# A change to a kernel

A Trainium2 kernel in raw Bass for eight cores. Each change is traced through the code before it is run; then its result is given, and at the end why.

## The reference

~~~python
import jax, jax.numpy as jnp
from jax import lax
import numpy as np
D_MODEL = 1024
BATCH = 4
SEQ = 4096
DEPTH = 2
PLE_DIM = 256
POOL_WINDOWS = (2, 4, 8, 16)
N_POOL_GROUPS = 4
POOL_WIDTH = D_MODEL
POOL_GROUP_DIM = POOL_WIDTH // N_POOL_GROUPS
SGU_WIDTH = D_MODEL
SGU_CHUNK = 128
SGU_GROUPS = 8
SGU_GROUP_DIM = SGU_WIDTH // SGU_GROUPS
N_BRANCH = 2
IN_WIDTH = POOL_WIDTH + 2 * SGU_WIDTH + N_BRANCH * D_MODEL
D_FF = 4 * D_MODEL
EPS = 1e-6
kernel_name = "hybrid_pool_sgu_gated_block"
def rmsnorm(x, g):
    xf = x.astype(jnp.float32)
    y = xf * lax.rsqrt(jnp.mean(xf * xf, axis=-1, keepdims=True) + EPS)
    return (y * g.astype(jnp.float32)).astype(x.dtype)
def layernorm(x, g, b):
    xf = x.astype(jnp.float32)
    mu = jnp.mean(xf, axis=-1, keepdims=True)
    xc = xf - mu
    y = xc * lax.rsqrt(jnp.mean(xc * xc, axis=-1, keepdims=True) + EPS)
    return (y * g.astype(jnp.float32) + b.astype(jnp.float32)).astype(x.dtype)
def pool_mixer(z, pool_w, pool_scale):
    B, S, _ = z.shape
    zf = z.astype(jnp.float32).reshape(B, S, N_POOL_GROUPS, POOL_GROUP_DIM)
    c = jnp.cumsum(zf, axis=1)
    t = jnp.arange(S)
    outs = []
    for gi, w in enumerate(POOL_WINDOWS):
        cg = c[:, :, gi]
        lagged = jnp.pad(cg, ((0, 0), (w, 0), (0, 0)))[:, :S]
        cnt = jnp.minimum(t + 1, w).astype(jnp.float32)[None, :, None]
        outs.append((cg - lagged) / cnt)
    pooled = (jnp.stack(outs, axis=2) - zf).astype(z.dtype)
    mixed = jnp.einsum('bsgc,gcd->bsgd', pooled, pool_w)
    return mixed.reshape(B, S, POOL_WIDTH) * pool_scale
def sgu_mixer(u, v, ln_g, ln_b, w_s, b_s):
    B, S, _ = v.shape
    n_chunks = S // SGU_CHUNK
    vn = layernorm(v, ln_g, ln_b).reshape(B, n_chunks, SGU_CHUNK, SGU_GROUPS, SGU_GROUP_DIM)
    causal = jnp.tril(jnp.ones((SGU_CHUNK, SGU_CHUNK), dtype=bool))
    ws = jnp.where(causal[None], w_s, jnp.zeros_like(w_s))
    mixed = jnp.einsum('hts,bcshd->bcthd', ws, vn) + b_s.T[None, None, :, :, None]
    return u * mixed.reshape(B, S, SGU_WIDTH)
def setup_inputs(seed: int = 0) -> dict:
    key = jax.random.key(seed)
    ks = jax.random.split(key, 24)
    def nrm(k, shape, scale):
        return jax.random.normal(k, shape, jnp.float32) * scale
    def gain(k, shape):
        return 1.0 + 0.05 * jax.random.normal(k, shape, jnp.float32)
    L, D = DEPTH, D_MODEL
    return {
        "x": nrm(ks[0], (BATCH, SEQ, D), 1.0),
        "p": nrm(ks[1], (DEPTH, BATCH, SEQ, PLE_DIM), 1.0),
        "pre_mix_g": gain(ks[2], (L, D)),
        "w_in": nrm(ks[3], (L, D, IN_WIDTH), D ** -0.5),
        "b_in": nrm(ks[4], (L, IN_WIDTH), 0.02),
        "pool_w": nrm(ks[5], (L, N_POOL_GROUPS, POOL_GROUP_DIM, POOL_GROUP_DIM), POOL_GROUP_DIM ** -0.5),
        "pool_scale": gain(ks[6], (L, POOL_WIDTH)),
        "sgu_ln_g": gain(ks[7], (L, SGU_WIDTH)),
        "sgu_ln_b": nrm(ks[8], (L, SGU_WIDTH), 0.02),
        "sgu_w_s": nrm(ks[9], (L, SGU_GROUPS, SGU_CHUNK, SGU_CHUNK), SGU_CHUNK ** -0.5),
        "sgu_b_s": 1.0 + 0.1 * jax.random.normal(ks[10], (L, SGU_GROUPS, SGU_CHUNK), jnp.float32),
        "w_pa": nrm(ks[11], (L, POOL_WIDTH, D), POOL_WIDTH ** -0.5),
        "w_pb": nrm(ks[12], (L, SGU_WIDTH, D), SGU_WIDTH ** -0.5),
        "w_o": nrm(ks[13], (L, D, D), D ** -0.5),
        "post_mix_g": gain(ks[14], (L, D)),
        "pre_ffn_g": gain(ks[15], (L, D)),
        "w_ff1": nrm(ks[16], (L, D, D_FF), D ** -0.5),
        "w_ff2": nrm(ks[17], (L, D_FF, D), D_FF ** -0.5),
        "post_ffn_g": gain(ks[18], (L, D)),
        "w_ple_gate": nrm(ks[19], (L, D, D), D ** -0.5),
        "w_ple_proj": nrm(ks[20], (L, PLE_DIM, D), PLE_DIM ** -0.5),
        "post_ple_g": gain(ks[21], (L, D)),
    }
def reference(x, p, pre_mix_g, w_in, b_in, pool_w, pool_scale, sgu_ln_g, sgu_ln_b, sgu_w_s,
              sgu_b_s, w_pa, w_pb, w_o, post_mix_g, pre_ffn_g, w_ff1, w_ff2, post_ffn_g,
              w_ple_gate, w_ple_proj, post_ple_g):
    B, S, D = x.shape
    for i in range(DEPTH):
        h = rmsnorm(x, pre_mix_g[i])
        proj = h @ w_in[i] + b_in[i]
        z = proj[..., :POOL_WIDTH]
        uv = jax.nn.gelu(proj[..., POOL_WIDTH:POOL_WIDTH + 2 * SGU_WIDTH])
        gates = jax.nn.sigmoid(proj[..., POOL_WIDTH + 2 * SGU_WIDTH:]).reshape(B, S, N_BRANCH, D)
        u, v = uv[..., :SGU_WIDTH], uv[..., SGU_WIDTH:]
        ya = pool_mixer(z, pool_w[i], pool_scale[i]) @ w_pa[i]
        yb = sgu_mixer(u, v, sgu_ln_g[i], sgu_ln_b[i], sgu_w_s[i], sgu_b_s[i]) @ w_pb[i]
        merged = gates[:, :, 0] * ya + gates[:, :, 1] * yb
        x = x + rmsnorm(merged @ w_o[i], post_mix_g[i])
        h = rmsnorm(x, pre_ffn_g[i])
        f = jnp.square(jax.nn.relu(h @ w_ff1[i])) @ w_ff2[i]
        x = x + rmsnorm(f, post_ffn_g[i])
        gate = jax.nn.sigmoid(x @ w_ple_gate[i])
        e = p[i] @ w_ple_proj[i]
        x = x + rmsnorm(gate * e, post_ple_g[i])
    return x
~~~

## The kernel

This version passes the check below. Parts that the changes do not touch are left out, as marked.

~~~python
import numpy as np
import concourse.bass as bass
import concourse.mybir as mybir
from contextlib import ExitStack
from concourse.bass_utils import run_bass_kernel_spmd
F32 = mybir.dt.float32
BF16 = mybir.dt.bfloat16
AF = mybir.ActivationFunctionType
ALU = mybir.AluOpType
D = 1024
L = 2
NCORES = 8
OWN = 2048
HALO = 128
NTOK = OWN + HALO
TT = 512
NTILE = 4
OWN0 = 32
COLS = OWN0 + TT
EPS = 1e-6
NBLK = 36
# ... lines 22 to 32 stand in the diff
    def __init__(self, const=False):
        self.w = None
        self.rs = []
        self.const = const
class Op:
    __slots__ = ("i", "eng", "fns", "ns", "deps", "sem", "inc", "table", "nominal", "late", "tok", "users",
                 "left", "ready", "end")
    def __init__(self, i, eng, fns, ns, deps, sem, inc, table, nominal, late):
        self.i, self.eng, self.fns, self.ns, self.deps = i, eng, fns, ns, deps
        self.sem, self.inc, self.table, self.nominal, self.late = sem, inc, table, nominal, late
# ... lines 43 to 45 left out
        self.ready = 0.0
        self.end = 0.0
class Prog:
    ENG = ("pe", "act", "dve", "pool", "sp")
# ... lines 50 to 55 left out
    def add_sem(self, key, handle):
        self.semh[key] = handle
    def _record(self, eng, fns, ns, reads, writes, sem, inc, table=None, late=0.0):
# ... lines 59 to 66 left out
        op = Op(len(self.ops), eng, fns, ns, deps, sem, inc, table, self.clock, late)
# ... lines 68 to 77 left out
    def op(self, eng, ns, fn, reads=(), writes=(), table=None, late=0.0):
        return self._record(eng, [fn], ns, reads, writes, eng, 1, table, late)
    def group(self, fns, ns, reads=(), writes=()):
        return self._record("pe", fns, ns, reads, writes, "pe", 1)
    def dma(self, eng, sem, fn, ns, reads=(), writes=()):
        return self._record(eng, [fn], ns, reads, writes, sem, 16)
    def _schedule(self):
        order = {k: [] for k in self.ENG}
# ... lines 86 to 88 left out
        for o in self.ops:
            o.left = len(o.deps)
            o.ready = 0.0
            for d in o.deps:
                d.users.append(o)
            if o.eng not in self.FREE:
# ... lines 95 to 101 stand in the diff
        while left:
            best = None
            for k in self.ENG:
                if k in self.FREE:
# ... lines 106 to 115 stand in the diff
                            x += 2500.0
                        if key is None or (x, o.i) < key:
                            pick, key = o, (x, o.i)
# ... lines 119 to 133 left out
            if k in self.FREE:
                pools[k].remove(o)
                dur = o.ns
                if o.table is not None and o.table != table:
# ... lines 138 to 143 stand in the diff
            else:
                head[k] += 1
                free[k] = t + 100.0
# ... lines 147 to 155 left out
    def build(self, final_eng, final):
        order = self._schedule()
# ... lines 158 to 162 left out
        for k in self.ENG:
            seen = {}
            q = self.q[k]
            for o in order[k]:
# ... lines 167 to 169 left out
                q.append(lambda e, fn=o.fns[-1], s=s, n=o.inc: fn(e).then_inc(s, n))
            if k == final_eng:
                self._waits(k, final, seen, q)
    def _waits(self, k, deps, seen, q):
# ... lines 174 to 182 left out
        for key, val in need.items():
            seen[key] = val
            s = self.semh[key]
            q.append(lambda e, s=s, val=val: e.wait_ge(s, val))
def R(n, const=False):
    return [Res(const) for _ in range(n)]
def act_ns(n, psum, ptrs=0):
    return (136.0 if psum else 190.0) + 0.833 * n + 93.0 * ptrs
def dve_ns(n, psum, rate=1.0):
    return (115.0 if psum else 185.0) + 1.042 * n / rate
def build_nc():
    nc = bass.Bass("TRN2", target_bir_lowering=False)
    xT = nc.dram_tensor("xT", [128, 8, NTOK], F32, kind="ExternalInput").ap()
# ... lines 196 to 202 left out
    P = Prog()
    with ExitStack() as es:
        def sb(name, shape, dt):
            return es.enter_context(nc.sbuf_tensor(name, shape, dt))
# ... lines 207 to 210 left out
        CPACK = sb("CPACK", [128, NCONST], F32)
        CV = CPACK[:, 0:L * 64]
        BIN = CPACK[:, L * 64:L * 96]
        CM = CPACK[:, L * 96:L * 96 + 128]
        PC = CPACK[:, L * 96 + 128:NCONST]
# ... lines 216 to 234 stand in the diff
                n = "AB"[s]
                self.xoff = 16 if s == 0 else 32
                self.X = sb("X" + n, [128, 8, COLS - self.xoff], F32)
# ... lines 238 to 244 left out
                both = sb("U56" + n, [128, 8 * (2 * COLS - self.off[5] - self.off[6])], BF16)
                w5 = 8 * (COLS - self.off[5])
                for i in range(7):
                    if i == 5:
                        self.U.append(both[:, 0:w5])
                    elif i == 6:
                        self.U.append(both[:, w5:w5 + 8 * (COLS - self.off[6])])
                    else:
# ... lines 253 to 262 stand in the diff
                for key in ("x", "o", "p", "e0", "e1"):
                    P.add_sem(key + n, es.enter_context(nc.semaphore("s_" + key + n)))
            def u(self, i, c, a, b):
                w = COLS - self.off[i]
                o = self.off[i]
                return self.U[i][:, c * w + a - o: c * w + b - o]
            def rr(self, i, b0, b1):
                cb = self.cb[i]
                return self.rU[i][b0 // cb: (b1 - 1) // cb + 1]
            def flat(self, i, b0, n, dt=F32):
                ap = self.U[i][:, b0 // 2: b0 // 2 + n * (2 if dt == F32 else 1)]
                return ap.bitcast(F32) if dt == F32 else ap
# ... lines 275 to 288 left out
        SA, SB = Stream(0), Stream(1)
# ... lines 290 to 301 left out
        def tmp():
            t = tmn[0]
            tmn[0] = (t + 1) % 3
            return t
# ... lines 306 to 311 left out
        def ps(bks, cbl):
            w = cbl[0][1]
            if len(bks) == 1:
                return PS[:, bks[0], 0:w]
            return PS[:, bks[0]:bks[0] + 2, 0:w]
        def sv(ap, cbl):
            return ap if len(cbl) == 1 else ap.rearrange("p (b w) -> p b w", b=2)
        stream = [(l, j) for _ in range(NTILE // 2) for l in range(L) for j in range(NBLK)]
        wstate = {"issued": 0, "cons": 0}
        def w_issue(behind=()):
            i = wstate["issued"]
            if i >= len(stream):
                return
            l, j = stream[i]
            b = i % NWBUF
            n = 2048 if j in SHORT_BLKS else BLK
            P.dma("pool", "w%d" % b,
                  lambda e: e.dma_start(out=WB[:, b, 0:n], in_=wst[l, j, :, 0:n]), 1.6 * n, reads=list(behind), writes=[rW[b]])
            wstate["issued"] += 1
        def w_take(n):
            i = wstate["cons"]
            wstate["cons"] += n
            return [(i + j) % NWBUF for j in range(n)]
        def cv(l, vi, c):
            col = (l * 8 + vi) * 8 + c
            return CV[:, col:col + 1]
        P.dma("sp", "cst", lambda e: e.dma_start(out=CPACK[:], in_=cpack_d), 700.0, writes=[rC])
# ... lines 339 to 344 stand in the diff
        HH = SA.flat(3, 0, 1024, BF16).rearrange("p (c t) -> p c t", c=8)
        rHH = SA.rr(3, 0, 2048)
        SQH = SA.flat(3, 2112, 1024, BF16).rearrange("p (c t) -> p c t", c=8)
        rSQH = SA.rr(3, 2112, 4160)
        RBH = SA.flat(3, 4224, 128)
        rRBH = SA.rr(3, 4224, 4736)
        NTH = SA.flat(4, 0, 1024, BF16)
        rNTH = SA.rr(4, 0, 2048)
        VTH = SA.flat(4, 2112, 1024)
        rVTH = SA.rr(4, 2112, 6208)
        def load_x(S, t):
            a = OWN0 if t else 16
            c0 = HALO + t * TT - (OWN0 - a)
# ... lines 358 to 363 stand in the diff
                i = 5 + h
                o = S.off[i]
# ... lines 366 to 371 stand in the diff
            P.dma("sp", "ws", lambda e: e.dma_start(out=wsf, in_=wsT_d[:, l * 1024:(l + 1) * 1024]), 3000.0, writes=rwsf)
# ... lines 373 to 382 stand in the diff
                    PS[:, bk[0], :], ONEF[:], wsf[:, hh * 512:(hh + 1) * 512], start=True, stop=True)],
                    4 * 512 * NS_COL, reads=[rOne] + rwsf, writes=[rPS[bk[0]]])
                for h4 in range(4):
# ... lines 386 to 418 left out
        class Pass:
# ... lines 420 to 472 left out
            def fm(self, b, rhs, rrhs, nk, evac, cbl=None, fis=range(4), kstride=512, kouter=False, perk=False,
# ... lines 474 to 495 left out
                for idx, fi in enumerate(fis):
# ... lines 497 to 506 left out
                    if after is not None:
                        after(fi)
                    yield
            def h(self, k, a, b):
# ... lines 511 to 531 stand in the diff
                o = S.zoff
                base = za if self.halo else 16
                col = l * 32 + fc
# ... lines 535 to 537 left out
                P.op("act", act_ns(zb - za, True, 1), lambda e: e.activation(
                    out=sv(zt[:, za - o: zb - o], self.zcbs), in_=ps(bks, self.zcbs), func=AF.Identity,
                    bias=BIN[:, col:col + 1]), reads=[rPS[bk] for bk in bks] + [rC], writes=rz)
# ... lines 541 to 573 left out
            def chunks(self):
                return ([-1] if (self.halo and self.l == 0) else []) + [0, 1, 2, 3]
            def v_stage(self, bs):
                S, l = self.S, self.l
                for c in self.chunks():
                    for half in range(2):
# ... lines 580 to 585 left out
                        else:
# ... lines 587 to 589 left out
                            rd = S.rU[0]
# ... lines 591 to 602 left out
                            out=ST[:, s, half, :], in_=o), reads=rv, writes=[rST[s]])
                        yield
                    P.op("dve", 150.0, lambda e, c=c, s=s: e.bn_aggr(
# ... lines 606 to 623 stand in the diff
                    else:
                        src, rs = self.vt(c)
# ... lines 626 to 646 stand in the diff
                n = b - a
                bf = BF[:, h * 128:(h + 1) * 128]
                if n == 512:
# ... lines 650 to 668 left out
            def sgu_head(self, h):
                S = self.S
                bk = banks(1)[0]
                fns = [lambda e, c=c: e.matmul(
                    PS[:, bk, c * 128:(c + 1) * 128], S.flat(2, c * 2048 + h * 256, 128, BF16),
# ... lines 674 to 683 stand in the diff
                    fns = []
                    for cc in range(2):
                        for bk, (c0, w) in zip(bks, self.cbs):
# ... lines 687 to 692 left out
                    rp = [rPS[bk] for bk in bks]
# ... lines 694 to 698 left out
                    else:
                        P.op("act", act_ns(self.n, True, 1), lambda e, bks=bks, gi=gi, out=out: e.activation(
                            out=out, in_=ps(bks, self.cbs), func=AF.Identity, scale=cv(l, V_PSCALE, gi)),
                            reads=rp + [rC], writes=[S.rU[0][gi]])
# ... lines 703 to 732 stand in the diff
                rp = [rPS[bk] for bk in bks]
                o, ro = S.f(units, oc, a, b)
                P.op("act", act_ns(self.n, True), lambda e: e.activation(
                    out=sv(self.sq(oc, a, b), self.cbs), in_=ps(bks, self.cbs), func=AF.Square),
                    reads=rp, writes=self.rsq(oc) + rp)
                if oc % 2:
                    P.op("act", act_ns(self.n, True, 1), lambda e: e.activation(
                        out=sv(o, self.cbs), in_=ps(bks, self.cbs), func=AF.Identity, scale=cv(l, vi, oc)),
                        reads=rp + [rC], writes=ro)
                else:
# ... lines 743 to 755 stand in the diff
                bks = tail_ones(self.sq, self.rsq, self.cbs)
                rsqrt_of(S.rb(a, b), S.rRB, bks, self.cbs)
# ... lines 758 to 785 left out
            def post_mix(self):
                self.norm()
# ... lines 788 to 809 stand in the diff
                for dc in range(8):
                    P.op("act", act_ns(self.n, False), lambda e, dc=dc: e.activation(
                        out=self.sq(dc, a, b), in_=S.x(dc, a, b), func=AF.Square), reads=[S.rX[dc]], writes=self.rsq(dc))
            def ffn_eps2(self):
# ... lines 814 to 816 left out
                rp = [rPS[bk] for bk in bks]
                P.op("dve", dve_ns(self.n, True), lambda e: e.tensor_scalar(
                    out=sv(S.rb(a, b), self.cbs), in0=ps(bks, self.cbs), scalar1=1.0 / D, scalar2=EPS,
                    op0=ALU.mult, op1=ALU.add), reads=rp, writes=[S.rRB])
# ... lines 821 to 827 stand in the diff
                    return S.u(u, c, c0, c1)
# ... lines 829 to 840 stand in the diff
                bks = tail_ones(self.sq, self.rsq, self.cbs)
                rb_ = S.rb(a, b)
# ... lines 843 to 849 left out
            def load_p(self):
                S = self.S
                a, b = self.r
                c0 = HALO + self.t * TT - (OWN0 - a)
                P.dma("pool", "pA" if S.s == 0 else "pB", lambda e: e.dma_start(
                    out=S.PB[:, :, 0:self.n], in_=pT[self.l, :, :, c0:c0 + self.n]), 1500.0, writes=[S.rPB])
# ... lines 856 to 862 stand in the diff
                        tb = tmp()
                        gate[fi] = tb
                        t = TMP[:, tb, 0:self.n]
                        P.op("act", act_ns(self.n, True), lambda e: e.activation(
                            out=sv(t, self.cbs), in_=ps(bks, self.cbs), func=AF.Sigmoid),
                            reads=[rPS[bk] for bk in bks], writes=[rTMP[tb]], table="sigmoid")
                    def after(fi, half=half, gate=gate):
                        oc = half * 4 + fi
                        tb = gate[fi]
                        t = TMP[:, tb, 0:self.n]
                        bks = banks(len(self.cbs))
                        rp = [rPS[bk] for bk in bks]
# ... lines 875 to 880 left out
                        P.op("dve", dve_ns(self.n, True), lambda e: e.tensor_tensor(
                            out=sv(o, self.cbs), in0=ps(bks, self.cbs), in1=sv(t, self.cbs), op=ALU.mult),
                            reads=rp + [rTMP[tb]], writes=ro)
# ... lines 884 to 894 stand in the diff
                def ev(fi, bks):
                    pend.append((fi, bks))
                for _ in self.fm(blk, lambda k, c0, c1: S.u(2, k, c0, c1), lambda k: [S.rU[2][k]], 8, ev, kouter=True):
                    while pend:
                        fi, bks = pend.pop(0)
                        evac(fi, bks)
                        after(fi)
                    yield
            def post_ple(self):
# ... lines 904 to 911 left out
        stores = []
        def w_done(S, n=1):
# ... lines 914 to 1011 stand in the diff
        prev.post_ple()
        P.build("sp", stores)
        with nc.Block() as block:
            @block.tensor
            def _(e):
# ... lines 1017 to 1019 left out
            def _(e):
# ... lines 1021 to 1023 left out
            def _(e):
# ... lines 1025 to 1027 left out
            def _(e):
# ... lines 1029 to 1031 left out
            def _(e):
# ... lines 1033 to 1037 left out
def _blk_k512(W, col0):
    K = W.shape[0]
    return W[:, col0:col0 + 512].reshape(K // 128, 128, 512).transpose(1, 0, 2).reshape(128, -1)
def _build_wstream(inp):
# ... lines 1042 to 1051 stand in the diff
        for j in range(8):
            ws[l, 17 + j] = _blk_k512(inp["w_ff1"][l], j * 512)
        w2 = inp["w_ff2"][l]
# ... lines 1055 to 1062 stand in the diff
    x, p = inp["x"], inp["p"]
    B, S, _ = x.shape
    wst = _build_wstream(inp)
# ... lines 1066 to 1074 left out
        for gi, c0 in enumerate((0, 1024, 3072, 4096)):
# ... lines 1076 to 1083 left out
        b, half = c // 2, c % 2
# ... lines 1085 to 1105 left out
    inp = {k: np.asarray(v, dtype=np.float32) for k, v in inputs.items()}
    B, S, _ = inp["x"].shape
# ... lines 1108 to 1114 left out
        b, half = c // 2, c % 2
# ... lines 1116 to 1118 left out
~~~

## The check

Each version is built for the chip and then run in the instruction-level simulator with its race detector on. The run must end, and the outputs must be finite and agree with the reference within bounds. A version can fail by a data race, a semaphore race, a deadlock, NaN or inf, wrong values, a read of memory that it has not written, or a refusal by the build. The simulator fills memory that was never written with NaN and refuses most reads of bytes that still belong to an earlier tile.

## Change 1, to the kernel above

~~~diff
--- before.py
+++ after.py
@@ -22,11 +22,13 @@
 NCONST = L * 96 + 128 + 80
 NWBUF = 4
 BLK = 4096
+SHORT_POOLW, SHORT_PROJ = 10, 34
 V_PREMIX, V_POSTMIX, V_PREFFN, V_POSTFFN, V_POSTPLE, V_PSCALE, V_LNG, V_LNB = range(8)
 POOL_WINDOWS = (2, 4, 8, 16)
-SHORT_BLKS = (10, 33)
+SHORT_BLKS = (SHORT_POOLW, SHORT_PROJ)
 SEM_NS = 90.0
 TABLE_NS = 1300.0
+HOLD_NS = 400.0
 NS_COL = 0.417
 class Res:
     __slots__ = ("w", "rs", "const")
@@ -95,7 +97,7 @@
                 queue[o.eng].append(o)
         head = {k: 0 for k in self.ENG}
         free = {k: 0.0 for k in self.ENG}
-        table = None
+        table, table_end = None, 0.0
         dma_free = 0.0
         pools = {k: [o for o in self.ops if o.eng == k and o.left == 0] for k in self.FREE}
         left = len(self.ops)
@@ -106,10 +108,14 @@
                     ps = pools[k]
                     if not ps:
                         continue
-                    t = max(free[k], min(o.ready for o in ps))
+                    def may(o):
+                        if o.table is None or o.table == table:
+                            return o.ready
+                        return max(o.ready, table_end + HOLD_NS)
+                    t = max(free[k], min(may(o) for o in ps))
                     pick, key = None, None
                     for o in ps:
-                        if o.ready > t:
+                        if may(o) > t:
                             continue
                         x = o.nominal + o.late
                         if o.table is not None and o.table != table:
@@ -138,6 +144,8 @@
                     dur += TABLE_NS
                     table = o.table
                 free[k] = o.end = t + dur
+                if o.table is not None:
+                    table_end = o.end
             elif k == "pe":
                 head[k] += 1
                 free[k] = o.end = t + o.ns
@@ -216,19 +224,24 @@
         ONEB = sb("ONEB", [128, 128], BF16)
         ONEF = sb("ONEF", [128, 128], F32)
         EPSC = sb("EPSC", [128, 1], F32)
+        EPSD = sb("EPSD", [128, 1], F32)
         TMP = sb("TMP", [128, 3, 528], F32)
         S1 = sb("S1", [128, COLS], F32)
         S2 = sb("S2", [128, COLS], F32)
         ZH = sb("ZH", [128, L, 8, 16], F32)
         T16 = sb("T16", [128, 16], F32)
         ST = sb("ST", [128, 2, 2, 6], F32)
+        MVA = sb("MVA", [128, 2, 5, 2], F32)
+        RSTD = sb("RSTD", [128, 2, 5], F32)
+        NMR = sb("NMR", [128, 2, 5], F32)
         PS = es.enter_context(nc.psum_tensor("PS", [128, 8, 512], F32))
-        for key in Prog.ENG + ("cst", "bv", "ws", "bs", "xh") + tuple("w%d" % i for i in range(NWBUF)):
+        for key in Prog.ENG + ("cst", "bv", "ws", "bs", "xh", "f0", "f1", "f2", "f3") + tuple("w%d" % i for i in range(NWBUF)):
             P.add_sem(key, es.enter_context(nc.semaphore("s_" + key)))
         rW, rPS, rTMP, rST = R(NWBUF), R(8), R(3), R(2)
         rBF, rWSB, rVB2, rS1, rS2, rT16 = (Res() for _ in range(6))
         rZH = [R(8) for _ in range(L)]
         rC, rOne = Res(), Res()
+        rRSTD, rNMR = Res(), Res()
         class Stream:
             def __init__(self, s):
                 self.s = s
@@ -253,10 +266,8 @@
                         self.U.append(sb("U%d%s" % (i, n), [128, 8 * (COLS - self.off[i])], BF16)[:, :])
                 self.RB = sb("RB" + n, [128, COLS - self.xoff], F32)
                 self.rRB = Res()
-                self.MVA = sb("MVA" + n, [128, 5, 2], F32)
-                self.RSTD = sb("RSTD" + n, [128, 5], F32)
-                self.NMR = sb("NMR" + n, [128, 5], F32)
-                self.rMV, self.rRSTD, self.rNMR = R(5), Res(), Res()
+                self.MVA, self.RSTD, self.NMR = MVA[:, s, :, :], RSTD[:, s, :], NMR[:, s, :]
+                self.rMV = R(5)
                 self.zoff = 0 if s == 0 else 16
                 self.zslots = 4 if s == 0 else 3
                 self.zn = 0
@@ -339,6 +350,7 @@
         P.op("dve", 100.0, lambda e: e.memset(ONEB[:], 1.0), writes=[rOne])
         P.op("dve", 100.0, lambda e: e.memset(ONEF[:], 1.0), writes=[rOne])
         P.op("dve", 100.0, lambda e: e.memset(EPSC[:], EPS), writes=[rOne])
+        P.op("act", 200.0, lambda e: e.activation(out=EPSD[:], in_=EPSC[:], func=AF.Ln), reads=[rOne], writes=[Res()], table="ln")
         rC.const = rOne.const = True
         XH = SA.flat(5, 0, 1024).rearrange("p (c t) -> p c t", c=8)
         rXH = SA.rr(5, 0, 4096)
@@ -358,6 +370,16 @@
             n = COLS - a
             P.dma("sp", "xA" if S.s == 0 else "xB", lambda e: e.dma_start(
                 out=S.X[:, :, a - S.xoff: COLS - S.xoff], in_=xT[:, :, c0:c0 + n]), 12000.0, writes=S.rX)
+        def load_first():
+            for d in range(4):
+                P.dma("sp", "f%d" % d, lambda e, d=d: e.dma_start(
+                    out=SA.X[:, 2 * d:2 * d + 2, :], in_=xT[:, 2 * d:2 * d + 2, HALO - 16:HALO + TT]), 2000.0,
+                    writes=SA.rX[2 * d:2 * d + 2])
+            P.dma("sp", "xh", lambda e: e.dma_start(out=XH, in_=xT[:, :, 0:HALO]), 2000.0, writes=rXH)
+            w_issue(SA.rX[4:6])
+            load_x(SB, 1)
+            for _ in range(NWBUF - 1):
+                w_issue(rXH)
         def load_x_early(S, t):
             c0 = HALO + t * TT
             for h in range(2):
@@ -366,6 +388,7 @@
                 ap = S.U[i][:, :].bitcast(F32).rearrange("p (c t) -> p c t", c=4)
                 P.dma("sp", "e%d" % h + "AB"[S.s], lambda e, h=h, ap=ap, o=o: e.dma_start(
                     out=ap[:, :, OWN0 - o: COLS - o], in_=xT[:, 4 * h:4 * h + 4, c0:c0 + TT]), 6000.0, writes=S.rU[i])
+        rw = [None]
         def sgu_setup(l, S, unit, b0):
             wsf = S.flat(unit, b0, 1024)
             rwsf = S.rr(unit, b0, b0 + 4096)
@@ -373,10 +396,13 @@
             P.dma("sp", "bs", lambda e: e.dma_start(out=BF[:], in_=bsbc_d[:, l * 1024:(l + 1) * 1024]), 3000.0,
                   writes=[rBF])
             w3 = wsf.rearrange("p (h t) -> p h t", h=8)
+            rw[0] = (wsf, rwsf)
             P.op("dve", dve_ns(1024, False), lambda e: e.tensor_tensor(
                 out=w3, in0=w3, in1=CM.unsqueeze(1).broadcast_to([128, 8, 128]), op=ALU.mult),
                 reads=[rC] + rwsf, writes=rwsf)
             P.op("dve", dve_ns(1024, False, 2), lambda e: e.tensor_copy(out=WSB[:], in_=wsf), reads=rwsf, writes=[rWSB])
+        def sgu_setup2(l):
+            wsf, rwsf = rw[0]
             for hh in range(2):
                 bk = banks(1)
                 P.group([lambda e, bk=bk, hh=hh: e.matmul(
@@ -511,21 +537,16 @@
                 return self.S.u(0, k, a, b)
             def rh(self, k):
                 return [self.S.rU[0][k]]
-            def z_stage(self, bs):
-                S, l = self.S, self.l
-                za, zb = self.zr
-                for half in range(2):
-                    def evac(fi, bks, half=half):
-                        fc = half * 4 + fi
-                        slot = S.zn % S.zslots
-                        S.zn += 1
-                        w = COLS - S.zoff
-                        b0 = slot * w * 4
-                        zt = S.flat(6, b0, w)
-                        rz = S.rr(6, b0, b0 + w * 4)
-                        self.pool_chunk(fc, zt, rz, bks)
-                    yield from self.fm(bs[half], self.h, self.rh, 8, evac, cbl=self.zcbs, kouter=(half == 0))
-                    w_done(S)
+            def z_half(self, b, half):
+                S = self.S
+                def evac(fi, bks):
+                    slot = S.zn % S.zslots
+                    S.zn += 1
+                    w = COLS - S.zoff
+                    b0 = slot * w * 4
+                    self.pool_chunk(half * 4 + fi, S.flat(6, b0, w), S.rr(6, b0, b0 + w * 4), bks)
+                yield from self.fm(b, self.h, self.rh, 8, evac, cbl=self.zcbs)
+                w_done(S)
             def pool_chunk(self, fc, zt, rz, bks):
                 S, l = self.S, self.l
                 za, zb = self.zr
@@ -606,18 +627,8 @@
                         out=S.MVA[:, c + 1, :], in_=ST[:, s, :, :].rearrange("p a b -> p (a b)")),
                         reads=[rST[s]], writes=[S.rMV[c + 1]])
                 w_done(S, 2)
-            def v_norm(self):
-                S = self.S
-                c0 = self.chunks()[0] + 1
-                P.op("act", 300.0, lambda e: e.activation(
-                    out=S.RSTD[:, c0:5], in_=S.MVA[:, c0:5, 1], func=AF.Ln, bias=EPSC[:, 0:1], scale=1.0),
-                    reads=S.rMV[c0:] + [rOne], writes=[S.rRSTD], table="ln")
-                P.op("act", 210.0, lambda e: e.activation(
-                    out=S.RSTD[:, c0:5], in_=S.RSTD[:, c0:5], func=AF.Exp, scale=-0.5),
-                    reads=[S.rRSTD], writes=[S.rRSTD], table="ln")
-                P.op("dve", 100.0, lambda e: e.scalar_tensor_tensor(
-                    out=S.NMR[:, c0:5], in0=S.MVA[:, c0:5, 0], scalar=-1.0, in1=S.RSTD[:, c0:5],
-                    op0=ALU.mult, op1=ALU.mult), reads=S.rMV[c0:] + [S.rRSTD], writes=[S.rNMR])
+            def v_normed(self):
+                S = self.S
                 for c in self.chunks():
                     if c < 0:
                         src, rs, dst, rd = VTH, rVTH, NTH, rNTH
@@ -626,21 +637,26 @@
                         dst, rd = S.flat(2, c * 2048, 1024, BF16), S.rr(2, c * 2048, c * 2048 + 2048)
                     P.op("act", act_ns(1024, False, 2), lambda e, c=c, src=src, dst=dst: e.activation(
                         out=dst, in_=src, func=AF.Identity, scale=S.RSTD[:, c + 1:c + 2], bias=S.NMR[:, c + 1:c + 2]),
-                        reads=rs + [S.rRSTD, S.rNMR], writes=rd)
-            def in_stage(self, bs, unit, func, table, bcol, after=None):
+                        reads=rs + [rRSTD, rNMR], writes=rd)
+            def in_half(self, b, unit, func, table, bcol, half, after=None):
                 S, l = self.S, self.l
-                a, b = self.r
-                for half in range(2):
-                    def evac(fi, bks, half=half):
-                        fc = half * 4 + fi
-                        col = l * 32 + bcol + fc
-                        P.op("act", act_ns(self.n, True, 1), lambda e: e.activation(
-                            out=sv(S.u(unit, fc, a, b), self.cbs), in_=ps(bks, self.cbs), func=func,
-                            bias=BIN[:, col:col + 1]), reads=[rPS[bk] for bk in bks] + [rC], writes=[S.rU[unit][fc]],
-                            table=table)
-                    af = None if after is None else (lambda fi, half=half: after(half * 4 + fi))
-                    yield from self.fm(bs[half], self.h, self.rh, 8, evac, after=af)
-                    w_done(S)
+                x0, x1 = self.r
+                def evac(fi, bks):
+                    fc = half * 4 + fi
+                    col = l * 32 + bcol + fc
+                    P.op("act", act_ns(self.n, True, 1), lambda e: e.activation(
+                        out=sv(S.u(unit, fc, x0, x1), self.cbs), in_=ps(bks, self.cbs), func=func,
+                        bias=BIN[:, col:col + 1]), reads=[rPS[bk] for bk in bks] + [rC], writes=[S.rU[unit][fc]],
+                        table=table)
+                yield from self.fm(b, self.h, self.rh, 8, evac, kouter=(unit == 3 and half == 0), after=after)
+                w_done(S)
+            def u_half(self, b, half):
+                return self.in_half(b, 3, AF.Gelu_apprx_tanh, "gelu", 8, half)
+            def ga_half(self, b, half):
+                return self.in_half(b, 4, AF.Sigmoid, "sigmoid", 16, half)
+            def gb_half(self, b, half):
+                return self.in_half(b, 5, AF.Sigmoid, "sigmoid", 24, half,
+                                    after=lambda fi: self.sgu_head(half * 4 + fi))
             def sgu_gate(self, h, src, rs, a, b):
                 S, l = self.S, self.l
                 tb = tmp()
@@ -674,10 +690,9 @@
                     WSB[:, h * 128:(h + 1) * 128], start=True, stop=True) for c in range(4)]
                 P.group(fns, 512 * NS_COL, reads=S.rU[2] + [rWSB], writes=[rPS[bk]])
                 self.sgu_gate(h, PS[:, bk, 0:512], [rPS[bk]], OWN0, COLS)
-            def pa_stage(self, bs):
+            def pm_stage(self, b4):
                 S, l = self.S, self.l
                 a, b = self.r
-                b4 = bs[0]
                 for gi in range(8):
                     g, dh = gi // 2, gi % 2
                     bks = banks(len(self.cbs))
@@ -703,30 +718,32 @@
                     if gi % 4 == 3:
                         yield
                 w_done(S)
-                for half in range(2):
-                    def evac(fi, bks, half=half):
-                        oc = half * 4 + fi
-                        P.op("dve", dve_ns(self.n, True), lambda e: e.tensor_tensor(
-                            out=sv(S.u(4, oc, a, b), self.cbs), in0=ps(bks, self.cbs), in1=sv(S.u(4, oc, a, b), self.cbs),
-                            op=ALU.mult), reads=[rPS[bk] for bk in bks] + [S.rU[4][oc]], writes=[S.rU[4][oc]])
-                    yield from self.fm(bs[1 + half], self.h, self.rh, 8, evac, perk=(half == 0))
-                    w_done(S)
-            def pb_stage(self, bs):
+            def pa_half(self, blk, half):
                 S = self.S
                 a, b = self.r
-                for half in range(2):
-                    def evac(fi, bks, half=half):
-                        oc = half * 4 + fi
-                        gb = S.u(5, oc, a, b)
-                        P.op("dve", dve_ns(self.n, True), lambda e: e.tensor_tensor(
-                            out=sv(gb, self.cbs), in0=ps(bks, self.cbs), in1=sv(gb, self.cbs), op=ALU.mult),
-                            reads=[rPS[bk] for bk in bks] + [S.rU[5][oc]], writes=[S.rU[5][oc]])
-                        P.op("dve", dve_ns(self.n, False, 2), lambda e: e.tensor_tensor(
-                            out=gb, in0=gb, in1=S.u(4, oc, a, b), op=ALU.add),
-                            reads=[S.rU[5][oc], S.rU[4][oc]], writes=[S.rU[5][oc]])
-                    yield from self.fm(bs[half], lambda k, c0, c1: S.u(3, k, c0, c1), lambda k: [S.rU[3][k]], 8, evac,
-                                       perk=(half == 0))
-                    w_done(S)
+                def evac(fi, bks):
+                    oc = half * 4 + fi
+                    ga = sv(S.u(4, oc, a, b), self.cbs)
+                    P.op("dve", dve_ns(self.n, True), lambda e: e.tensor_tensor(
+                        out=ga, in0=ps(bks, self.cbs), in1=ga, op=ALU.mult),
+                        reads=[rPS[bk] for bk in bks] + [S.rU[4][oc]], writes=[S.rU[4][oc]])
+                yield from self.fm(blk, self.h, self.rh, 8, evac, perk=(half == 0))
+                w_done(S)
+            def pb_half(self, blk, half):
+                S = self.S
+                a, b = self.r
+                def evac(fi, bks):
+                    oc = half * 4 + fi
+                    gb = S.u(5, oc, a, b)
+                    P.op("dve", dve_ns(self.n, True), lambda e: e.tensor_tensor(
+                        out=sv(gb, self.cbs), in0=ps(bks, self.cbs), in1=sv(gb, self.cbs), op=ALU.mult),
+                        reads=[rPS[bk] for bk in bks] + [S.rU[5][oc]], writes=[S.rU[5][oc]])
+                    P.op("dve", dve_ns(self.n, False, 2), lambda e: e.tensor_tensor(
+                        out=gb, in0=gb, in1=S.u(4, oc, a, b), op=ALU.add),
+                        reads=[S.rU[5][oc], S.rU[4][oc]], writes=[S.rU[5][oc]])
+                yield from self.fm(blk, lambda k, c0, c1: S.u(3, k, c0, c1), lambda k: [S.rU[3][k]], 8, evac,
+                                   perk=(half == 0))
+                w_done(S)
             def evac_O(self, units, oc, bks, vi):
                 S, l = self.S, self.l
                 a, b = self.r
@@ -743,13 +760,12 @@
                     P.op("dve", dve_ns(self.n, True), lambda e: e.tensor_scalar(
                         out=sv(o, self.cbs), in0=ps(bks, self.cbs), scalar1=cv(l, vi, oc), scalar2=None, op0=ALU.mult),
                         reads=rp + [rC], writes=ro)
-            def o_stage(self, bs):
-                S = self.S
-                for half in range(2):
-                    yield from self.fm(bs[half], lambda k, c0, c1: S.u(5, k, c0, c1), lambda k: [S.rU[5][k]], 8,
-                                       lambda fi, bks, half=half: self.evac_O((2, 3), half * 4 + fi, bks, V_POSTMIX),
-                                       perk=(half == 0))
-                    w_done(S)
+            def o_half(self, blk, half):
+                S = self.S
+                yield from self.fm(blk, lambda k, c0, c1: S.u(5, k, c0, c1), lambda k: [S.rU[5][k]], 8,
+                                   lambda fi, bks: self.evac_O((2, 3), half * 4 + fi, bks, V_POSTMIX),
+                                   kouter=(half == 0))
+                w_done(S)
             def norm(self):
                 S = self.S
                 a, b = self.r
@@ -788,22 +804,21 @@
                 self.residual((2, 3), hunit=0, hvi=V_PREFFN)
             def acts(self, k):
                 return 2 + k // 8, k % 8
-            def ff1_stage(self, bs, first):
+            def ff1_block(self, blk, j):
                 S = self.S
                 a, b = self.r
-                for i, blk in enumerate(bs):
-                    def evac(fi, bks, i=i):
-                        u, c = self.acts((first + i) * 4 + fi)
-                        tb = tmp()
-                        t = TMP[:, tb, 0:self.n]
-                        rp = [rPS[bk] for bk in bks]
-                        P.op("act", act_ns(self.n, True), lambda e: e.activation(
-                            out=sv(t, self.cbs), in_=ps(bks, self.cbs), func=AF.Relu), reads=rp, writes=[rTMP[tb]])
-                        P.op("dve", dve_ns(self.n, True), lambda e: e.tensor_tensor(
-                            out=sv(S.u(u, c, a, b), self.cbs), in0=ps(bks, self.cbs), in1=sv(t, self.cbs), op=ALU.mult),
-                            reads=rp + [rTMP[tb]], writes=[S.rU[u][c]])
-                    yield from self.fm(blk, self.h, self.rh, 8, evac, kouter=(first + i == 0))
-                    w_done(S)
+                def evac(fi, bks):
+                    u, c = self.acts(j * 4 + fi)
+                    tb = tmp()
+                    t = TMP[:, tb, 0:self.n]
+                    rp = [rPS[bk] for bk in bks]
+                    P.op("act", act_ns(self.n, True), lambda e: e.activation(
+                        out=sv(t, self.cbs), in_=ps(bks, self.cbs), func=AF.Relu), reads=rp, writes=[rTMP[tb]])
+                    P.op("dve", dve_ns(self.n, True), lambda e: e.tensor_tensor(
+                        out=sv(S.u(u, c, a, b), self.cbs), in0=ps(bks, self.cbs), in1=sv(t, self.cbs), op=ALU.mult),
+                        reads=rp + [rTMP[tb]], writes=[S.rU[u][c]])
+                yield from self.fm(blk, self.h, self.rh, 8, evac, kouter=(j == 0))
+                w_done(S)
             def ffn_eps(self):
                 S = self.S
                 a, b = self.r
@@ -821,7 +836,7 @@
                 P.op("dve", dve_ns(self.n, False), lambda e: e.scalar_tensor_tensor(
                     out=S.rb(a, b), in0=S.rb(a, b), scalar=EPS, in1=S.rb(a, b), op0=ALU.mult, op1=ALU.mult),
                     reads=[S.rRB], writes=[S.rRB])
-            def ff2_stage(self, bs, first):
+            def ff2_block(self, blk, j):
                 S = self.S
                 def rhs(k, c0, c1):
                     u, c = self.acts(k)
@@ -829,12 +844,9 @@
                 def rrhs(k):
                     u, c = self.acts(k)
                     return [S.rU[u][c]]
-                for i, blk in enumerate(bs):
-                    j = first + i
-                    yield from self.fm(blk, rhs, rrhs, 32,
-                                       lambda fi, bks, j=j: self.evac_O((6, 0), j, bks, V_POSTFFN),
-                                       fis=[0], kstride=128)
-                    w_done(S)
+                yield from self.fm(blk, rhs, rrhs, 32, lambda fi, bks: self.evac_O((6, 0), j, bks, V_POSTFFN),
+                                   fis=[0], kstride=128)
+                w_done(S)
             def post_ffn(self):
                 S = self.S
                 a, b = self.r
@@ -856,7 +868,7 @@
             def ple_stage(self, bs):
                 S = self.S
                 a, b = self.r
-                bp = bs[0]
+                bp = bs[1]
                 for half in range(2):
                     gate = {}
                     def evac(fi, bks, half=half, gate=gate):
@@ -884,11 +896,12 @@
                         P.op("act", act_ns(self.n, False), lambda e: e.activation(
                             out=self.sq(oc, a, b), in_=o, func=AF.Square), reads=ro, writes=self.rsq(oc))
                     if half == 0:
-                        yield from self.ple_first(bs[1], evac, after)
+                        yield from self.ple_first(bs[0], evac, after)
+                        w_done(S)
                     else:
                         yield from self.fm(bs[2], lambda k, c0, c1: S.u(2, k, c0, c1), lambda k: [S.rU[2][k]], 8, evac,
                                            after=after)
-                w_done(S, 3)
+                w_done(S, 2)
             def ple_first(self, blk, evac, after):
                 S = self.S
                 pend = []
@@ -914,98 +927,86 @@
             if S.s == 1:
                 for _ in range(n):
                     w_issue()
-        def run(gen, inserts=()):
+        def run(gens, inserts=()):
             ins = sorted(inserts, key=lambda x: x[0])
             i = 0
-            for _ in gen:
-                while ins and ins[0][0] <= i:
-                    ins.pop(0)[1]()
-                i += 1
+            for gen in gens:
+                for _ in gen:
+                    while ins and ins[0][0] <= i:
+                        ins.pop(0)[1]()
+                    i += 1
             for _, fn in ins:
                 fn()
-        load_x(SA, 0)
-        P.dma("sp", "xh", lambda e: e.dma_start(out=XH, in_=xT[:, :, 0:HALO]), 3000.0, writes=rXH)
-        w_issue()
-        load_x(SB, 1)
-        for _ in range(NWBUF - 1):
-            w_issue(SA.rX)
-        sgu_setup_at = (SB, 5, 0)
+        def v_norm():
+            P.op("act", 300.0, lambda e: e.activation(
+                out=RSTD[:], in_=MVA[:, :, :, 1], func=AF.Ln, bias=EPSC[:, 0:1], scale=1.0),
+                reads=SA.rMV + SB.rMV + [rOne], writes=[rRSTD], table="ln")
+            P.op("act", 210.0, lambda e: e.activation(out=RSTD[:], in_=RSTD[:], func=AF.Exp, scale=-0.5),
+                 reads=[rRSTD], writes=[rRSTD], table="ln")
+            P.op("dve", 100.0, lambda e: e.scalar_tensor_tensor(
+                out=NMR[:], in0=MVA[:, :, :, 0], scalar=-1.0, in1=RSTD[:], op0=ALU.mult, op1=ALU.mult),
+                reads=SA.rMV + SB.rMV + [rRSTD], writes=[rNMR])
+        P.op("dve", 60.0, lambda e: e.memset(MVA[:], 1.0), writes=SA.rMV + SB.rMV)
+        load_first()
         first = Pass(SA, 0, 0)
-        first.halo_norm()
         first.premix_squares()
         first.premix_norm()
+        first.halo_norm()
         bias_setup()
+        sgu_setup(0, SA, 2, 0)
         prev = None
         for st in range(NTILE // 2):
             for l in range(L):
                 A, B = Pass(SA, st, l), Pass(SB, st, l)
                 nxt = (st, 1) if l == 0 else ((st + 1, 0) if st + 1 < NTILE // 2 else None)
-                bs = w_take(2)
-                ins = []
+                def both(n, gens, ia=(), ib=()):
+                    bs = w_take(n)
+                    run(gens(A, bs), ia)
+                    run(gens(B, bs), ib)
+                ia = []
                 if prev is not None:
-                    ins.append((0, prev.post_ple))
-                ins.append((0 if prev is None else 6, B.premix_squares))
-                ins.append((2 if prev is None else 7, B.premix_norm))
-                if prev is None:
-                    ins.append((5, lambda: sgu_setup(0, *sgu_setup_at)))
-                run(A.z_stage(bs), ins)
+                    ia.append((0, prev.post_ple))
+                ia += [(4 if prev is None else 0, B.premix_squares), (6 if prev is None else 9, B.premix_norm),
+                       (10, lambda: sgu_setup2(l))]
+                both(3, lambda T, w: [T.u_half(w[0], 0), T.u_half(w[1], 1), T.z_half(w[2], 0)], ia)
                 if prev is not None and prev.last:
                     load_x(SB, B.t)
-                run(B.z_stage(bs))
-                bs = w_take(2)
-                run(A.v_stage(bs))
-                run(B.v_stage(bs))
-                A.v_norm()
-                B.v_norm()
-                bs = w_take(2)
-                run(A.in_stage(bs, 3, AF.Gelu_apprx_tanh, "gelu", 8))
+                bs = w_take(3)
+                run([A.v_stage(bs), A.ga_half(bs[2], 0)])
+                run([B.v_stage(bs)])
+                v_norm()
+                A.v_normed()
+                B.v_normed()
+                run([B.ga_half(bs[2], 0)])
                 if st == 0 and l == 0:
                     A.sgu_halo()
-                run(B.in_stage(bs, 3, AF.Gelu_apprx_tanh, "gelu", 8))
-                bs = w_take(2)
-                run(A.in_stage(bs, 4, AF.Sigmoid, "sigmoid", 16, after=A.sgu_head))
-                run(B.in_stage(bs, 4, AF.Sigmoid, "sigmoid", 16, after=B.sgu_head))
-                bs = w_take(2)
-                run(A.in_stage(bs, 5, AF.Sigmoid, "sigmoid", 24))
-                run(B.in_stage(bs, 5, AF.Sigmoid, "sigmoid", 24))
-                bs = w_take(3)
-                run(A.pa_stage(bs))
-                run(B.pa_stage(bs))
-                bs = w_take(2)
-                run(A.pb_stage(bs))
-                run(B.pb_stage(bs))
-                bs = w_take(2)
-                run(A.o_stage(bs))
-                run(B.o_stage(bs), [(0, A.post_mix)])
-                for j in range(0, 8, 2):
-                    bs = w_take(2)
-                    ia, ib = [], []
-                    if j == 0:
-                        ia = [(0, B.post_mix), (3, A.ffn_eps)]
-                        ib = [(0, A.ffn_eps2)]
-                        A.load_p()
-                        B.load_p()
-                    elif j == 2:
-                        ia = [(0, B.ffn_eps), (5, B.ffn_eps2)]
-                    run(A.ff1_stage(bs, j), ia)
-                    run(B.ff1_stage(bs, j), ib)
-                for j in range(0, 8, 2):
-                    bs = w_take(2)
-                    run(A.ff2_stage(bs, j))
-                    run(B.ff2_stage(bs, j), [(0, A.post_ffn)] if j == 6 else [])
-                if nxt is not None:
-                    sgu_setup(nxt[1], SA, 0, 4 * SA.cb[0])
+                both(3, lambda T, w: [T.z_half(w[0], 1), T.ga_half(w[1], 1), T.gb_half(w[2], 0)])
+                both(3, lambda T, w: [T.gb_half(w[0], 1), T.pm_stage(w[1]), T.pa_half(w[2], 0)])
+                both(2, lambda T, w: [T.pa_half(w[0], 1), T.pb_half(w[1], 0)])
+                both(3, lambda T, w: [T.pb_half(w[0], 1), T.o_half(w[1], 0), T.o_half(w[2], 1)],
+                     (), [(0, A.post_mix)])
+                both(3, lambda T, w: [T.ff1_block(w[j], j) for j in range(3)],
+                     [(0, B.post_mix), (4, A.ffn_eps), (11, A.ffn_eps2)], [(4, B.ffn_eps)])
+                A.load_p()
+                B.load_p()
+                both(3, lambda T, w: [T.ff1_block(w[j], 3 + j) for j in range(3)], [(1, B.ffn_eps2)])
+                both(2, lambda T, w: [T.ff1_block(w[j], 6 + j) for j in range(2)])
+                both(2, lambda T, w: [T.ff2_block(w[j], j) for j in range(2)])
+                both(3, lambda T, w: [T.ff2_block(w[j], 2 + j) for j in range(3)])
+                both(3, lambda T, w: [T.ff2_block(w[j], 5 + j) for j in range(3)], (), [(0, A.post_ffn)])
                 bs = w_take(3)
                 if nxt is not None and A.last:
                     load_x_early(SA, 2 * nxt[0])
-                run(A.ple_stage(bs), [(0, B.post_ffn)])
+                run([A.ple_stage(bs)], [(0, B.post_ffn)])
+                if nxt is not None:
+                    sgu_setup(nxt[1], SA, 2, 0)
                 if nxt is not None and B.last:
                     load_x_early(SB, 2 * nxt[0] + 1)
                 ins = [(0, A.post_ple)]
                 if nxt is not None:
                     NA = Pass(SA, *nxt)
-                    ins += [(4, NA.premix_squares), (7, NA.premix_norm)]
-                run(B.ple_stage(bs), ins)
+                    ins += [(0, NA.premix_squares), (7, NA.premix_norm)]
+                run([B.ple_stage(bs)], ins)
                 if nxt is not None and A.last:
                     load_x(SA, 2 * nxt[0])
                 prev = B
@@ -1042,10 +1043,10 @@
     ws = np.zeros((L, NBLK, 128, BLK), np.float32)
     for l in range(L):
         w_in = inp["w_in"][l]
-        order = [0, 512, 2048, 2560, 1024, 1536, 3072, 3584, 4096, 4608]
+        order = [1024, 1536, 0, 2048, 2560, 3072, 512, 3584, 4096, 4608]
         for j, c0 in enumerate(order):
             ws[l, j] = _blk_k512(w_in, c0)
-        ws[l, 10, :, :2048] = inp["pool_w"][l].reshape(4, 2, 128, 256).transpose(2, 0, 1, 3).reshape(128, 2048)
+        ws[l, SHORT_POOLW, :, :2048] = inp["pool_w"][l].reshape(4, 2, 128, 256).transpose(2, 0, 1, 3).reshape(128, 2048)
         for i, name in enumerate(("w_pa", "w_pb", "w_o")):
             for half in range(2):
                 ws[l, 11 + 2 * i + half] = _blk_k512(inp[name][l], half * 512)
@@ -1055,8 +1056,8 @@
         for j in range(8):
             ws[l, 25 + j] = w2[:, j * 128:(j + 1) * 128].reshape(32, 128, 128).transpose(1, 0, 2).reshape(128, BLK)
         for half in range(2):
-            ws[l, 34 + half] = _blk_k512(inp["w_ple_gate"][l], half * 512)
-        ws[l, 33, :, :2048] = inp["w_ple_proj"][l].reshape(2, 128, 1024).transpose(1, 0, 2).reshape(128, 2048)
+            ws[l, 33 + 2 * half] = _blk_k512(inp["w_ple_gate"][l], half * 512)
+        ws[l, SHORT_PROJ, :, :2048] = inp["w_ple_proj"][l].reshape(2, 128, 1024).transpose(1, 0, 2).reshape(128, 2048)
     return ws
 _NC_CACHE = {}
 def make_in_maps(inp):
~~~

### Trace

1. Inventory in diff order.
- Constants: proj moves from block 33 to 34, and `HOLD_NS` is added.
- Scheduler: ops that need another activation table are held back by `may(o)`, and `table_end` is tracked.
- Buffers: `EPSD` is added. `MVA`, `RSTD` and `NMR` become shared `[128,2,5(,2)]` buffers. Semaphores f0..f3 are added, and `rRSTD`, `rNMR` become global.
- A Ln warm-up is added on ACT.
- `load_first` replaces the first load. `sgu_setup` is split into `sgu_setup` and `sgu_setup2`.
- Stages are split: half stages for z, u, ga, gb, pa, pb and o, a separate pm stage, and single blocks for ff1 and ff2. `v_norm` covers both streams, and `v_normed` applies it.
- ple takes gate, proj, gate.
- The main loop is reordered, and the weight order with it.

2. Scheduler. Could a pick be empty? `t = max(free[k], min(may(o) for o in ps))`, and only ops with `may(o) > t` are skipped, so the op at the minimum always qualifies. An op enters a pool when its `left` is 0, so the emitted order should still follow the dependencies. No cycle arises from the hold.

3. Weight blocks per layer. The takes are 3, 3, 3, 3, 2, 3, 3, 3, 2, 2, 3, 3, 3, which sum to 36 = `NBLK`. Contents against uses:
- Blocks 0, 1 hold columns 1024, 1536 (u); block 2 holds 0 (z first half).
- Blocks 3, 4 hold 2048, 2560 (v); block 5 holds 3072 (ga first half).
- Block 6 holds 512 (z second half), 7 holds 3584 (ga second half), 8 and 9 hold 4096 and 4608 (gb).
- Block 10 is pool_w, then pa 11, 12, pb 13, 14, o 15, 16, ff1 from 17, ff2 from 25.
- Block 33 is gate 0, 34 proj, 35 gate 1, and `bp = bs[1]` is proj.
All match.

4. Weight slots. Four blocks are issued at the start: one in `load_first`, then `NWBUF - 1`. Stream B issues one per block it finishes. After the first take of 3, seven are issued, and the second take uses blocks 3 to 5, so each is issued before use. In ple, `w_done(S)` after half 0 refills the slot of `bs[0]`, and `w_done(S, 2)` refills the other two after half 1. Each refill is recorded after the reads of that slot. This closes.

5. `load_first`. The SA.X width is 544 - 16 = 528, and the source `HALO - 16:HALO + TT` is also 528 wide. Four DMAs of two chunks each cover all 8 chunks, each on its own semaphore. The last tile of the loop still uses `load_x`. No fault here.

6. Shared statistics. Does `v_norm` read an unwritten slot? Slot 0 of stream B gets no chunk -1. `memset(MVA[:], 1.0)` with `writes=SA.rMV + SB.rMV` covers it, and Ln(1 + eps) is finite. `EPSD` is written and never read in the printed lines. The Ln and Exp operands are small SBUF views, and the scalar_tensor_tensor is on the Vector engine with SBUF operands. Legal, and the growth is a few bytes.

7. Weight setup for the gate. `sgu_setup(0, SA, 2, 0)` fills SA unit 2, bytes 0 to 4095; `sgu_setup2` reads them at insert 10. In the first trip A's first run yields 16 times, eight of them in the first u half, and 10 falls inside the second u half. `v_normed`, which writes unit 2, comes later. The order holds.

8. Moved stages against the halo buffers. These lines are unchanged: `HH = SA.flat(3, 0, 1024, BF16)`, `NTH = SA.flat(4, 0, 1024, BF16)`, `VTH = SA.flat(4, 2112, 1024)`. So HH starts at unit 3's first byte, NTH fills unit 4 bytes 0 to 2047, and VTH bytes 2112 to 6207. The offset 2112 is 2 x 1056, which fits chunks of 528 bf16 columns, so NTH would lie in chunks 0 and 1 and VTH in chunks 2 to 5. Does anything now write units 3 and 4 while these live?

9. Unit 4. The old order was v for A and B, then `A.v_norm()`, which turned VTH into NTH, then `A.sgu_halo()`, and only then the gate stage on unit 4. The new order is `run([A.v_stage(bs), A.ga_half(bs[2], 0)])`, then B's v, `v_norm()`, `A.v_normed()`, and later `A.sgu_halo()`. `ga_half` is `in_half(b, 4, AF.Sigmoid, "sigmoid", 16, half)`, whose evac has `out=sv(S.u(unit, fc, x0, x1), ...)` for fc 0 to 3. In stream A these are unit 4 chunks 0 to 3.

10. First trip, st 0, l 0, A with the halo: `chunks()` starts with -1 (`sgu_halo` is called only in this trip). `A.ga_half` overwrites chunks 2 and 3, bytes 2112 to 4223, the first 528 floats of VTH. Then `v_normed` for c = -1 takes `src, rs, dst, rd = VTH, rVTH, NTH, rNTH`. It reads sigmoid pairs as floats for half of the features and writes NTH over chunks 0 and 1, which hold ga for output channels 0 to 255.

11. Is the gate rewritten before its use? `A.ga_half(w[1], 1)` writes only fc 4 to 7. `pa_half` then multiplies `ga = sv(S.u(4, oc, a, b), ...)`, for oc 0 and 1, by the ya product. Those gates are layer-normed halo values, not sigmoids. No printed line restores them.

12. Unit 3. `A.u_half` now runs before `A.v_stage` and writes unit 3 chunks 0 to 3, over HH. The halo branch of `v_stage`, which presumably takes HH, lies in omitted lines; if it reads HH, the halo v is wrong too. Step 11 does not depend on this.

13. Could this be a race instead? `rNTH` and `rVTH` are `SA.rr(4, ...)`, slices of the same `rU[4]` list that `in_half` lists in `writes=[S.rU[unit][fc]]`. The dependency tracker therefore orders each overwrite, and the wrong order is the recorded one. The simulator's written-memory rule does not fire either, because the bytes belong to one tensor and were written.

14. Could it become NaN? The pairs read as floats have a positive sigmoid bf16 at most 1 in the upper half, which is finite. RSTD comes from a variance plus eps. The results stay finite.

15. Remaining places. `gb_half` calls `sgu_head` for head fi + 4 * half, after `v_normed`, and pm overwrites unit 0 only after gb has read h. `sgu_setup` for the next layer goes into SA unit 2 after A's ple, whose gate matmuls read unit 2. `ib` inserts for ffn_eps follow A's in order. Where v's float tiles lie, and pooled's unit, stands in omitted lines.

16. Weighing. The certain fault is the gate half moved ahead of the halo's normalisation: in A's first tile of layer 0, two of eight gate chunks are replaced by order-one signed values, and the halo's normed v is mixed with gates. On a quarter of each core's tokens this spoils merged strongly, and layer 1 carries it on. It is ordered and finite, and every schedule meets it, so the forecast is wrong values.

Verdict before the run: it gives wrong values (chance of passing: 4 in 100).

### Result

The version gave wrong values.

~~~text
output 0 (4, 4096, 1024): relative error 1.954e-01 (under 2e-2 is asked for); farthest at (0, 21, 603): -5.935133934020996 for 0.5690561532974243
~~~

## Trying a fix

Steps 9 to 12 found it: relative error 1.954e-01, farthest at (0, 21, 603), lies in A's first tile. `HH`, `VTH` and `NTH` need bytes outside units 3 and 4. `SB` unit 2 waits for `B.v_normed()`; `A.sgu_halo()` must precede that, and `bias_setup()` precedes `HH`.

~~~diff
--- before.py
+++ after.py
@@ -355,14 +355,14 @@
         XH = SA.flat(5, 0, 1024).rearrange("p (c t) -> p c t", c=8)
         rXH = SA.rr(5, 0, 4096)
-        HH = SA.flat(3, 0, 1024, BF16).rearrange("p (c t) -> p c t", c=8)
-        rHH = SA.rr(3, 0, 2048)
+        HH = SB.flat(2, 0, 1024, BF16).rearrange("p (c t) -> p c t", c=8)
+        rHH = SB.rr(2, 0, 2048)
         SQH = SA.flat(3, 2112, 1024, BF16).rearrange("p (c t) -> p c t", c=8)
         rSQH = SA.rr(3, 2112, 4160)
         RBH = SA.flat(3, 4224, 128)
         rRBH = SA.rr(3, 4224, 4736)
-        NTH = SA.flat(4, 0, 1024, BF16)
-        rNTH = SA.rr(4, 0, 2048)
-        VTH = SA.flat(4, 2112, 1024)
-        rVTH = SA.rr(4, 2112, 6208)
+        NTH = SB.flat(2, 0, 1024, BF16)
+        rNTH = SB.rr(2, 0, 2048)
+        VTH = SB.flat(2, 2112, 1024)
+        rVTH = SB.rr(2, 2112, 6208)
         def load_x(S, t):
             a = OWN0 if t else 16
@@ -948,4 +948,5 @@
                 reads=SA.rMV + SB.rMV + [rRSTD], writes=[rNMR])
         P.op("dve", 60.0, lambda e: e.memset(MVA[:], 1.0), writes=SA.rMV + SB.rMV)
+        bias_setup()
         load_first()
         first = Pass(SA, 0, 0)
@@ -953,5 +954,4 @@
         first.premix_norm()
         first.halo_norm()
-        bias_setup()
         sgu_setup(0, SA, 2, 0)
         prev = None
@@ -977,8 +977,8 @@
                 v_norm()
                 A.v_normed()
+                if st == 0 and l == 0:
+                    A.sgu_halo()
                 B.v_normed()
                 run([B.ga_half(bs[2], 0)])
-                if st == 0 and l == 0:
-                    A.sgu_halo()
                 both(3, lambda T, w: [T.z_half(w[0], 1), T.ga_half(w[1], 1), T.gb_half(w[2], 0)])
                 both(3, lambda T, w: [T.gb_half(w[0], 1), T.pm_stage(w[1]), T.pa_half(w[2], 0)])
~~~

A's u and ga halves no longer touch halo bytes. `NTH` reuses `HH` bytes only after v has read them; `VTH` ends at 6208, inside the 8192 bytes that four normalised chunks need. The `SB` resources order `B.v_normed()` after the halo's readers. No memory is added. The risk is a left-out writer of `SB` unit 2 or a left-out literal address; both seem unlikely, so a pass is likely. Chance of passing: 84 in 100.

The patched version passed the check.

The run confirms the repair together, on the simulator and not on a chip. It cures the gate fault. `B.v_normed()` now writes over the halo views, so `A.sgu_halo()` has to stay ahead of it. "need bytes outside units 3 and 4" is too strict for a single view: the first gate half skips unit 4's chunks 4 to 7, 4224 bytes at the inferred width, which can hold `HH` or `VTH` but not both. "no longer touch halo bytes" overlooks `SQH` and `RBH`, still in `SA` unit 3; their user, presumably `halo_norm()` alone, is emitted before the u halves. Moving `bias_setup()` guessed at left-out lines, untested alone.

## Why change 1 failed

The deciding rule is read from the `reads=` and `writes=` lists, since the body of `_record` is left out: dependencies recorded in emission order preserve a wrong overwrite. Once a view is written, its last reader must therefore be emitted before another stage writes the same bytes, and no write of the view may come between that stage's write and its reader. Before the change, emission order gave that: v ran before u, and `A.sgu_halo()` ran before the unit 4 gates.

The trace in hindsight. The trace's forecast of wrong values was right. Steps 9 to 11 decided it, and step 12's `HH` overwrite is a likely second fault, which the patched version lacks. One overstatement: step 16 says "two of eight gate chunks are replaced" and step 10 "writes NTH over chunks 0 and 1"; `NTH` is 2048 bytes, so with the inferred 528-column chunk, chunk 1 keeps its last 64 bytes, 32 columns. Step 11's "layer-normed halo values" fits only chunk 1: by step 10 the first 528 values of `NTH`, which fill chunk 0, come from sigmoid pairs. Step 7's yield count and step 12's halo reader rested on left-out lines. The failing run settles that the values stay finite. The farthest point, token 21, speaks for the gate damage: by the reference the halo's layer 0 output reaches a core's own tokens only through layer 1's pool windows of at most 16 tokens, so `HH` damage that stayed in the halo could reach only the first 15. Neither run shows whether `HH` was damaged as well.

To carry over. When stages are reordered, list each scratch view aliased into a stage's unit, and check that its last read and last write still fall on the right side of that stage's writes. Recorded dependencies order the overwrite but do not make it correct.
